# Merging the value projections of two middle head pairs into one 512-column pass, and reordering the gate projections of the differential-attention phase around it

A Trainium2 kernel in Tile, reviewed for correctness before it was run.

## The reference

~~~python
import math
import jax, jax.numpy as jnp
from jax import lax
import numpy as np
D_MODEL = 2048
BATCH = 1
SEQ = 512
DEPTH = 1
CHUNK = 64
PLE_DIM = 256
D_MIX = D_MODEL
RET_WIDTH = D_MIX // 2
DIFF_WIDTH = D_MIX - RET_WIDTH
RET_HEADS = 8
RET_DV = RET_WIDTH // RET_HEADS
RET_DK = RET_DV // 2
DIFF_HEADS = 8
DIFF_DV = DIFF_WIDTH // DIFF_HEADS
DIFF_DH = DIFF_DV // 2
Q_BLOCK = 128
ROPE_BASE = 10000.0
EPS = 1e-6
RET_Q_COLS = RET_HEADS * RET_DK
RET_K_COLS = RET_HEADS * RET_DK
RET_V_COLS = RET_WIDTH
RET_G_COLS = RET_WIDTH
DIFF_Q_COLS = DIFF_HEADS * 2 * DIFF_DH
DIFF_K_COLS = DIFF_HEADS * 2 * DIFF_DH
DIFF_V_COLS = DIFF_WIDTH
DIFF_G_COLS = DIFF_WIDTH
D_IN = RET_Q_COLS + RET_K_COLS + RET_V_COLS + RET_G_COLS + DIFF_Q_COLS + DIFF_K_COLS + DIFF_V_COLS + DIFF_G_COLS
kernel_name = 'hybrid_retention_diffattn_layer'
F32 = jnp.float32
def rmsnorm(t, g):
    tf = t.astype(F32)
    out = tf * lax.rsqrt(jnp.mean(tf * tf, axis=-1, keepdims=True) + EPS) * g.astype(F32)
    return out.astype(t.dtype)
def rope(t, cos, sin):
    half = t.shape[-1] // 2
    t1, t2 = t[..., :half], t[..., half:]
    c = cos[None, :, None, :]
    s = sin[None, :, None, :]
    return jnp.concatenate([t1 * c - t2 * s, t1 * s + t2 * c], axis=-1)
def retention(q, k, v):
    b, s = q.shape[:2]
    n = s // CHUNK
    log_g = jnp.log1p(-jnp.exp2(-5.0 - jnp.arange(RET_HEADS, dtype=F32)))
    idx = jnp.arange(CHUNK, dtype=F32)
    d_intra = jnp.exp(jnp.abs(idx[:, None] - idx[None, :])[None] * log_g[:, None, None])
    xi = jnp.exp((idx + 1.0)[None, :] * log_g[:, None])
    zeta = jnp.exp((CHUNK - 1.0 - idx)[None, :] * log_g[:, None])
    g_chunk = jnp.exp(CHUNK * log_g)
    qc = q.astype(F32).reshape(b, n, CHUNK, RET_HEADS, RET_DK)
    kc = k.astype(F32).reshape(b, n, CHUNK, RET_HEADS, RET_DK)
    vc = v.astype(F32).reshape(b, n, CHUNK, RET_HEADS, RET_DV)
    scores = jnp.einsum('bnihd,bnjhd->bnhij', qc, kc) * d_intra
    intra = jnp.einsum('bnhij,bnjhe->bnihe', scores, vc)
    kv = jnp.einsum('bnjhd,bnjhe,hj->nbhde', kc, vc, zeta)
    def step(state, kv_n):
        return state * g_chunk[None, :, None, None] + kv_n, state
    _, r_prev = lax.scan(step, jnp.zeros((b, RET_HEADS, RET_DK, RET_DV), F32), kv)
    cross = jnp.einsum('bnihd,nbhde->bnihe', qc, r_prev) * xi.T[None, None, :, :, None]
    return (intra + cross).reshape(b, s, RET_HEADS, RET_DV)
def diff_attention(q, k, v, lam):
    b, s = q.shape[:2]
    nb = s // Q_BLOCK
    scale = DIFF_DH ** -0.5
    key_chunk = jnp.arange(s) // CHUNK
    kf = k.astype(F32)
    vf = v.astype(F32)
    qb = (q.astype(F32) * scale).reshape(b, nb, Q_BLOCK, DIFF_HEADS, 2, DIFF_DH).transpose(1, 0, 2, 3, 4, 5)
    def block(args):
        q_blk, blk = args
        q_chunk = (blk * Q_BLOCK + jnp.arange(Q_BLOCK)) // CHUNK
        mask = key_chunk[None, :] <= q_chunk[:, None]
        sc = jnp.einsum('bqhcd,bkhcd->bhcqk', q_blk, kf)
        sc = jnp.where(mask, sc, -jnp.inf)
        pr = jax.nn.softmax(sc, axis=-1)
        attn = pr[:, :, 0] - lam * pr[:, :, 1]
        return jnp.einsum('bhqk,bkhe->bqhe', attn, vf)
    out = lax.map(block, (qb, jnp.arange(nb)))
    return out.transpose(1, 0, 2, 3, 4).reshape(b, s, DIFF_HEADS, DIFF_DV)
def setup_inputs(seed: int = 0) -> dict:
    key = jax.random.key(seed)
    ks = jax.random.split(key, 20)
    nrm = lambda k_, shape: jax.random.normal(k_, shape, F32)
    return {
        'x': nrm(ks[0], (BATCH, SEQ, D_MODEL)),
        'p': nrm(ks[1], (DEPTH, BATCH, SEQ, PLE_DIM)),
        'attn_norm': 1.0 + 0.01 * nrm(ks[2], (DEPTH, D_MODEL)),
        'w_in': nrm(ks[3], (DEPTH, D_MODEL, D_IN)) * D_MODEL ** -0.5,
        'ret_gn': 1.0 + 0.01 * nrm(ks[4], (DEPTH, RET_WIDTH)),
        'diff_qn': 1.0 + 0.01 * nrm(ks[5], (DEPTH, DIFF_DH)),
        'diff_kn': 1.0 + 0.01 * nrm(ks[6], (DEPTH, DIFF_DH)),
        'diff_lq1': 0.1 * nrm(ks[7], (DEPTH, DIFF_DH)),
        'diff_lk1': 0.1 * nrm(ks[8], (DEPTH, DIFF_DH)),
        'diff_lq2': 0.1 * nrm(ks[9], (DEPTH, DIFF_DH)),
        'diff_lk2': 0.1 * nrm(ks[10], (DEPTH, DIFF_DH)),
        'diff_subln': 1.0 + 0.01 * nrm(ks[11], (DEPTH, DIFF_DV)),
        'w_out': nrm(ks[12], (DEPTH, D_MIX, D_MODEL)) * D_MIX ** -0.5,
        'ple_norm': 1.0 + 0.01 * nrm(ks[13], (DEPTH, D_MODEL)),
        'w_ple_gate': nrm(ks[14], (DEPTH, D_MODEL, D_MODEL)) * D_MODEL ** -0.5,
        'w_ple_proj': nrm(ks[15], (DEPTH, PLE_DIM, D_MODEL)) * PLE_DIM ** -0.5,
    }
def reference(x, p, attn_norm, w_in, ret_gn, diff_qn, diff_kn, diff_lq1, diff_lk1, diff_lq2, diff_lk2, diff_subln, w_out, ple_norm, w_ple_gate, w_ple_proj):
    b, s, _ = x.shape
    pos = jnp.arange(s, dtype=F32)
    inv_freq = ROPE_BASE ** (-jnp.arange(RET_DK // 2, dtype=F32) / (RET_DK // 2))
    ang = pos[:, None] * inv_freq[None, :]
    cos, sin = jnp.cos(ang), jnp.sin(ang)
    o1 = RET_Q_COLS
    o2 = o1 + RET_K_COLS
    o3 = o2 + RET_V_COLS
    o4 = o3 + RET_G_COLS
    o5 = o4 + DIFF_Q_COLS
    o6 = o5 + DIFF_K_COLS
    o7 = o6 + DIFF_V_COLS
    h = x
    for i in range(DEPTH):
        u = rmsnorm(h, attn_norm[i])
        z = u @ w_in[i]
        rq, rk, rv, rg, dq, dk, dv, dg = jnp.split(z, [o1, o2, o3, o4, o5, o6, o7], axis=-1)
        rq = rope(rq.reshape(b, s, RET_HEADS, RET_DK).astype(F32), cos, sin)
        rk = rope(rk.reshape(b, s, RET_HEADS, RET_DK).astype(F32), cos, sin) * RET_DK ** -0.5
        ro = retention(rq, rk, rv.reshape(b, s, RET_HEADS, RET_DV))
        ro = rmsnorm(ro, ret_gn[i].reshape(RET_HEADS, RET_DV)).reshape(b, s, RET_WIDTH)
        ro = ro * jax.nn.silu(rg.astype(F32))
        lam_init = 0.8 - 0.6 * math.exp(-0.3 * i)
        lam = (jnp.exp(jnp.sum(diff_lq1[i].astype(F32) * diff_lk1[i].astype(F32)))
               - jnp.exp(jnp.sum(diff_lq2[i].astype(F32) * diff_lk2[i].astype(F32))) + lam_init)
        dq = rmsnorm(dq.reshape(b, s, DIFF_HEADS, 2, DIFF_DH), diff_qn[i])
        dk = rmsnorm(dk.reshape(b, s, DIFF_HEADS, 2, DIFF_DH), diff_kn[i])
        do = diff_attention(dq, dk, dv.reshape(b, s, DIFF_HEADS, DIFF_DV), lam)
        do = rmsnorm(do, diff_subln[i]) * (1.0 - lam_init)
        do = do.reshape(b, s, DIFF_WIDTH) * jax.nn.silu(dg.astype(F32))
        mixed = jnp.concatenate([ro, do], axis=-1).astype(h.dtype)
        h = h + mixed @ w_out[i]
        gate = jax.nn.sigmoid(rmsnorm(h, ple_norm[i]) @ w_ple_gate[i])
        h = h + gate * (p[i] @ w_ple_proj[i])
    return h
_first_inputs = setup_inputs
def setup_inputs(seed=0):
    import zlib
    import numpy as np
    out = dict(_first_inputs(seed))
    spreads = {}
    factors = {'attn_norm': 6.205,
     'ret_gn': 59.335,
     'diff_qn': 8.0,
     'diff_kn': 8.0,
     'diff_lq1': 29.584,
     'diff_lk1': 46.096,
     'diff_lq2': 29.401,
     'diff_lk2': 44.706,
     'diff_subln': 64.0,
     'ple_norm': 64.0,
     'p': 2.668,
     'w_ple_gate': 4.004,
     'w_ple_proj': 2.668}
    for name, (base, spread) in spreads.items():
        noise = np.random.default_rng([zlib.crc32(name.encode()), seed]).standard_normal(out[name].shape)
        drawn = base * np.exp(spread * noise) if base else spread * noise
        out[name] = __import__('jax').numpy.asarray(drawn.astype(out[name].dtype))
    for name, factor in factors.items():
        out[name] = (out[name] * factor).astype(out[name].dtype)
    return out
_narrow_inputs = setup_inputs
def setup_inputs(seed=0):
    out = dict(_narrow_inputs(seed))
    wider = {'attn_norm': 3.03, 'ret_gn': 6.46, 'ple_norm': 12.0, 'w_ple_gate': 3.29}
    for name, times in wider.items():
        mean = out[name].mean()
        out[name] = (mean + times * (out[name] - mean)).astype(out[name].dtype)
    return out
_drawn_inputs = setup_inputs
def setup_inputs(seed=0):
    import zlib
    import numpy as np
    out = dict(_drawn_inputs(seed))
    spreads = {}
    factors = {}
    for name, (base, spread) in spreads.items():
        noise = np.random.default_rng([zlib.crc32(name.encode()), seed]).standard_normal(out[name].shape)
        drawn = base * np.exp(spread * noise) if base else spread * noise
        out[name] = __import__('jax').numpy.asarray(drawn.astype(out[name].dtype))
    for name, factor in factors.items():
        out[name] = (out[name] * factor).astype(out[name].dtype)
    return out
~~~

## The kernel before

This version passed the check below.

~~~python
from collections import defaultdict
from contextlib import ExitStack
from functools import partial
import numpy as np
import concourse.bass as bass
import concourse.tile as tile
from concourse import mybir
from concourse.masks import make_identity
from concourse._compat import with_exitstack
F32 = mybir.dt.float32
F32R = mybir.dt.float32r
AF = mybir.ActivationFunctionType
ALU = mybir.AluOpType
AX = mybir.AxisListType
P = 128
S = 512
D = 2048
KB = D // P
EPS = 1e-6
CW = 256
OFF_RQ, OFF_RK, OFF_RV, OFF_RG = 0, 512, 1024, 2048
OFF_DQ, OFF_DK, OFF_DV, OFF_DG = 3072, 4096, 5120, 6144
NEG = -1.0e30
AHEAD = 600
WARM = 8
SCORES = ((7, 11, 15, 19), (9, 13, 17, 21))
TURNS = ((10, 14, 18, 22), (12, 16, 20, 24))
VALUES = (25, 29)
NORMS = (28, 32)
QK = (4, 6)
RET = (0, 2, 2, 5, 7, 4, 3)
NORM_SET = "natural_log_exp_and_others"
def f(ap):
    return ap.bitcast(F32)
@with_exitstack
def tile_layer(
    ctx: ExitStack,
    tc: tile.TileContext,
    xT: bass.AP,
    pT: bass.AP,
    w_in: bass.AP,
    w_out: bass.AP,
    w_gate: bass.AP,
    w_proj: bass.AP,
    cols: bass.AP,
    lams: bass.AP,
    cosT: bass.AP,
    sinT: bass.AP,
    decay: bass.AP,
    outT: bass.AP,
):
    nc = tc.nc
    PSUM = bass.MemoryType.PSUM
    const = ctx.enter_context(tc.tile_pool(name="const", bufs=1))
    upool = ctx.enter_context(tc.tile_pool(name="upool", bufs=1))
    wpool = ctx.enter_context(tc.tile_pool(name="wpool", bufs=4))
    onp = ctx.enter_context(tc.tile_pool(name="onp", bufs=1))
    tmp = ctx.enter_context(tc.tile_pool(name="tmp", bufs=2))
    small = ctx.enter_context(tc.tile_pool(name="small", bufs=4))
    ps = ctx.enter_context(tc.tile_pool(name="ps", bufs=1, space=PSUM))
    def bank(tag, bufs, name):
        return ps.tile([P, S], F32, tag=tag, name=name, bufs=bufs)
    nc.scalar.preload_act_table_set(NORM_SET)
    ident = const.tile([P, P], F32, name="ident")
    make_identity(nc, ident)
    ones = const.tile([P, P], F32R, name="ones")
    nc.vector.memset(f(ones), 1.0)
    bd = const.tile([P, P], F32R, name="bd")
    nc.vector.memset(f(bd), 0.0)
    nc.vector.memset(f(bd)[0:64, 0:64], 1.0)
    nc.vector.memset(f(bd)[64:128, 64:128], 1.0)
    ct = const.tile([P, 43], F32, name="ct")
    nc.sync.dma_start(ct, cols)
    g_attn, g_ple, g_ret = ct[:, 0:16], ct[:, 16:32], ct[:, 32:40]
    g_dk = ct[:, 41:42]
    eps1 = const.tile([P, 1], F32, name="eps1")
    nc.vector.memset(eps1, EPS)
    eps2 = const.tile([P, 1], F32, name="eps2")
    nc.vector.memset(eps2, 2 * EPS)
    g_dq = const.tile([P, 1], F32, name="g_dq")
    nc.vector.tensor_scalar(g_dq, ct[:, 40:41], 0.125, None, ALU.mult)
    g_sub = const.tile([P, 1], F32, name="g_sub")
    nc.vector.tensor_scalar(g_sub, ct[:, 42:43], 0.8, None, ALU.mult)
    def split(hi, lo, src, gain=None):
        if gain is None:
            nc.scalar.activation(hi, src, AF.Copy)
            nc.vector.tensor_tensor(lo, src, f(hi), ALU.subtract)
        else:
            nc.scalar.activation(hi, src, AF.Copy, scale=gain)
            nc.vector.scalar_tensor_tensor(lo, src, gain, f(hi), ALU.mult, ALU.subtract)
    def mm3(out, ah, al, bh, bl, start, stop):
        nc.tensor.matmul(out, lhsT=ah, rhs=bh, start=start, stop=False, skip_group_check=True)
        nc.tensor.matmul(out, lhsT=ah, rhs=bl, start=False, stop=False, skip_group_check=True)
        nc.tensor.matmul(out, lhsT=al, rhs=bh, start=False, stop=stop, skip_group_check=True)
    def wchunk(wd, n0, nk, name):
        wv = wd.rearrange("(kb p) n -> p kb n", p=P)
        for k0 in range(0, nk, 4):
            kn = min(4, nk - k0)
            with tc.high_priority(offset=AHEAD):
                raw = wpool.tile([P, 4, CW], F32, tag="wraw", name=f"wr_{name}_{k0}", bufs=2)
                nc.sync.dma_start(raw[:, :kn, :], wv[:, k0:k0 + kn, n0:n0 + CW])
            for s in range(0, kn, 2):
                with tc.high_priority(offset=AHEAD):
                    wh = wpool.tile([P, 2, CW], F32R, tag="whi", name=f"wh_{name}_{k0 + s}")
                    wl = wpool.tile([P, 2, CW], F32R, tag="wlo", name=f"wl_{name}_{k0 + s}")
                    split(wh, wl, raw[:, s:s + 2, :])
                yield k0 + s, wh, wl
    def fm_products(acc, k, nk, wh, wl, mh, ml):
        for j in range(2):
            c = slice(j * P, (j + 1) * P)
            mm3(acc[j], wh[:, c], wl[:, c], mh[k], ml[k], k == 0, k == nk - 1)
    u_hi, u_lo = [], []
    def v_products(acc, k, wh, wl):
        for t in range(4):
            c = slice(t * P, (t + 1) * P)
            o = acc[t // 2][:, (t % 2) * CW:(t % 2 + 1) * CW]
            mm3(o, u_hi[k][:, c], u_lo[k][:, c], wh, wl, k == 0 and t % 2 == 0, k == KB - 1)
    agenda = defaultdict(list)
    clock = [0]
    def after(n, *todo):
        agenda[clock[0] + n].extend(todo)
    def tick():
        clock[0] += 1
        for step in agenda.pop(clock[0], ()):
            step()
    def run(job):
        for _ in job:
            tick()
    def flush():
        while agenda:
            tick()
    def proj_fm(wd, n0, nk, mh, ml, name, done, tag=("acc", 4)):
        acc = [bank(*tag, f"acc_{name}_{j}") for j in range(2)]
        for k0, wh, wl in wchunk(wd, n0, nk, name):
            for s in range(2):
                fm_products(acc, k0 + s, nk, wh[:, s, :], wl[:, s, :], mh, ml)
            if k0 + 2 < nk:
                yield
        done(acc)
        yield
    def proj_v(n0, name, done, tag=("acc", 4)):
        acc = [bank(*tag, f"acc_{name}_{j}") for j in range(2)]
        for k0, wh, wl in wchunk(w_in, n0, KB, name):
            for s in range(2):
                v_products(acc, k0 + s, wh[:, s, :], wl[:, s, :])
            if k0 + 2 < KB:
                yield
        done(acc)
        yield
    rcol = const.tile([P, 4], F32, name="rcol")
    R1 = const.tile([P, S], F32, name="R1")
    def split_v(acc, pool, name):
        vh = pool.tile([P, 4, CW], F32R, tag="vh", name=f"vh_{name}")
        vl = pool.tile([P, 4, CW], F32R, tag="vl", name=f"vl_{name}")
        for t in range(4):
            o = acc[t // 2][:, (t % 2) * CW:(t % 2 + 1) * CW]
            split(vh[:, t, :], vl[:, t, :], o, rcol[:, t:t + 1])
        return vh, vl
    def rsqrt(y, z, ss, scale):
        nc.scalar.activation(y, ss, AF.Ln, scale=scale)
        nc.scalar.activation(y, y, AF.Exp, scale=-0.5)
        nc.scalar.activation(z, y, AF.Square)
        nc.vector.scalar_tensor_tensor(z, ss, -0.5 * scale, z, ALU.mult, ALU.mult)
    def row_norm(ssum):
        def rms_inv(out, src, a, y, z):
            nc.vector.tensor_scalar(a, src, 1.0 / D, EPS, ALU.mult, ALU.add)
            rsqrt(y, z, a, 1.0)
            nc.vector.scalar_tensor_tensor(out, z, 1.5, y, ALU.add, ALU.mult)
        sh = tmp.tile([P, S], F32R, tag="hi", name="s1h", bufs=1)
        sl = tmp.tile([P, S], F32R, tag="lo", name="s1l", bufs=1)
        split(sh, sl, ssum)
        pc = bank("tp", 1, "rc_ps")
        for t in range(4):
            c = slice(t * P, (t + 1) * P)
            nc.tensor.matmul(pc[:, 2 * t:2 * t + 2], lhsT=sh[:, c], rhs=ones[:, 0:2],
                             start=True, stop=False, skip_group_check=True)
            nc.tensor.matmul(pc[:, 2 * t:2 * t + 2], lhsT=sl[:, c], rhs=ones[:, 0:2],
                             start=False, stop=True, skip_group_check=True)
        pr = bank("o", 1, "r1_ps")
        nc.tensor.matmul(pr, lhsT=ones, rhs=sh, start=True, stop=False)
        nc.tensor.matmul(pr, lhsT=ones, rhs=sl, start=False, stop=True)
        rms_inv(rcol, pc[:, 0:8].rearrange("p (t two) -> p t two", two=2)[:, :, 0],
                *(small.tile([P, 4], F32, tag="sts", name=f"rc{i}") for i in range(3)))
        rms_inv(R1, pr, tmp.tile([P, S], F32, tag="t0", name="r1a"),
                tmp.tile([P, S], F32, tag="y", name="r1y", bufs=1),
                tmp.tile([P, S], F32, tag="sq", name="r1z"))
    def squares(src, eps, name, pool=tmp):
        sq = pool.tile([P, S], F32, tag="sq", name=f"sq_{name}", bufs=2)
        nc.scalar.activation(sq, src, AF.Square)
        sh = pool.tile([P, S], F32R, tag="hi", name=f"sqh_{name}", bufs=1)
        sl = pool.tile([P, S], F32R, tag="lo", name=f"sql_{name}", bufs=1)
        nc.scalar.activation(sh, sq, AF.Identity, bias=eps)
        nc.vector.scalar_tensor_tensor(sl, sq, eps, f(sh), ALU.add, ALU.subtract)
        return sq, sh, sl
    def squares2(src, eps2, name, pool):
        lo, hi = slice(0, 64), slice(64, P)
        sq = pool.tile([P, S], F32, tag="sq", name=f"sq_{name}", bufs=2)
        s2 = pool.tile([P, S], F32R, tag="hi", name=f"sqh_{name}", bufs=1)
        sb = pool.tile([P, S], F32, tag="sqb", name=f"sqb_{name}", bufs=1)
        nc.scalar.activation(sq[lo], src[lo], AF.Square)
        nc.scalar.activation(sb[lo], src[hi], AF.Square)
        nc.vector.tensor_tensor(sq[lo], sq[lo], sb[lo], ALU.add)
        nc.scalar.activation(s2[lo], sq[lo], AF.Identity, bias=eps2[lo])
        nc.vector.scalar_tensor_tensor(s2[hi], sq[lo], eps2[lo], f(s2)[lo], ALU.add, ALU.subtract)
        return sq, s2, None
    def normed(t, sq, sel, width, tag, name, cut=None):
        z, sh, sl = sq
        ss = bank(tag, 1, f"ss_{name}")
        nc.tensor.matmul(ss, lhsT=sel, rhs=sh, start=True, stop=sl is None)
        if sl is not None:
            nc.tensor.matmul(ss, lhsT=sel, rhs=sl, start=False, stop=True)
        y = tmp.tile([P, S], F32, tag="y", name=f"y_{name}", bufs=1)
        rsqrt(y, z, ss, 1.0 / width)
        if cut is not None:
            nc.vector.scalar_tensor_tensor(y, ss, cut, y, ALU.is_lt, ALU.mult)
        nc.vector.tensor_tensor(t, t, y, ALU.mult)
        nc.vector.scalar_tensor_tensor(t, z, 1.5, t, ALU.add, ALU.mult)
    with ExitStack() as st:
        xp = st.enter_context(tc.tile_pool(name="xp", bufs=1))
        ssum = xp.tile([P, S], F32, name="ssum")
        warm = bank("tp", 1, "warm")
        wide = xp.tile([P, S], F32R, name="wide")
        nc.vector.memset(f(wide), 1.0)
        for _ in range(WARM):
            nc.tensor.matmul(warm, lhsT=wide[:, :P], rhs=wide, start=True, stop=True)
        start = [[bank(*tag, f"acc_{name}0_{j}") for j in range(2)]
                 for tag, name in ((("acc", 4), "dv"), (("sc", 2), "dq"))]
        for k in range(KB):
            xt = xp.tile([P, S], F32, tag=f"xt{k}", name=f"xt{k}")
            nc.sync.dma_start(xt, xT[k * P:(k + 1) * P, :])
            if k % 2 == 0:
                raw, wh, wl = ([wpool.tile([P, 2, CW], dt, tag=tag, name=f"{tag}{i}_{k}", bufs=n)
                                for i in range(2)] for tag, dt, n in
                               (("wraw", F32, 2), ("whi", F32R, 4), ("wlo", F32R, 4)))
            for i, off in enumerate((OFF_DV, OFF_DQ)):
                nc.sync.dma_start(raw[i][:, k % 2, :], w_in[k * P:(k + 1) * P, off:off + CW])
            uh = upool.tile([P, S], F32R, tag=f"uh{k}", name=f"uh{k}")
            ul = upool.tile([P, S], F32R, tag=f"ul{k}", name=f"ul{k}")
            split(uh, ul, xt, g_attn[:, k:k + 1])
            u_hi.append(uh)
            u_lo.append(ul)
            for i in range(2):
                split(wh[i][:, k % 2, :], wl[i][:, k % 2, :], raw[i][:, k % 2, :])
            v_products(start[0], k, wh[0][:, k % 2, :], wl[0][:, k % 2, :])
            fm_products(start[1], k, KB, wh[1][:, k % 2, :], wl[1][:, k % 2, :], u_hi, u_lo)
            sq = ssum if k == 0 else tmp.tile([P, S], F32, tag="sq", name=f"xsq{k}")
            nc.scalar.activation(sq, xt, AF.Square)
            if k:
                nc.vector.tensor_tensor(ssum, ssum, sq, ALU.add)
        row_norm(ssum)
    lt = const.tile([P, 4, 64], F32, name="lt")
    nc.sync.dma_start(lt, lams)
    lsum = const.tile([P, 2], F32, name="lsum")
    lpr = const.tile([P, 2, 64], F32, name="lpr")
    nc.vector.tensor_tensor(lpr[:, 0, :], lt[:, 0, :], lt[:, 1, :], ALU.mult)
    nc.vector.tensor_tensor(lpr[:, 1, :], lt[:, 2, :], lt[:, 3, :], ALU.mult)
    nc.vector.tensor_reduce(lsum, lpr, AX.X, ALU.add)
    lexp = const.tile([P, 2], F32, name="lexp")
    nc.scalar.activation(lexp, lsum, AF.Exp)
    lam = const.tile([P, 1], F32, name="lam")
    nc.vector.tensor_tensor(lam, lexp[:, 0:1], lexp[:, 1:2], ALU.subtract)
    nc.vector.tensor_scalar(lam, lam, 0.2, None, ALU.add)
    coef = const.tile([P, 2], F32, name="coef")
    labs = const.tile([P, 1], F32, name="labs")
    nc.vector.scalar_tensor_tensor(labs, lam, -1.0, lam, ALU.mult, ALU.max)
    nc.vector.tensor_scalar(labs, labs, 1.0, None, ALU.max)
    nc.vector.reciprocal(coef[:, 0:1], labs)
    nc.vector.scalar_tensor_tensor(coef[:, 1:2], lam, -1.0, coef[:, 0:1], ALU.mult, ALU.mult)
    eps_d = const.tile([P, 1], F32, name="eps_d")
    nc.vector.tensor_scalar(eps_d, coef[:, 0:1], coef[:, 0:1], EPS, ALU.mult, ALU.mult)
    nc.vector.tensor_scalar(eps_d, eps_d, 2.0**-62, 2.0, ALU.max, ALU.mult)
    thr = const.tile([P, 1], F32, name="thr")
    nc.vector.tensor_scalar(thr, coef[:, 0:1], 0.5, 2.0**64, ALU.min, ALU.mult)
    nc.vector.tensor_scalar(thr, thr, thr, None, ALU.mult)
    def silus(acc, out, back):
        for j in range(2):
            nc.vector.tensor_tensor(out[j], acc[j], R1, ALU.mult)
        for j in range(2):
            ins = nc.scalar.activation(out[j], out[j], AF.Silu)
        if back:
            with tc.issue_after(ins.ins):
                nc.scalar.preload_act_table_set(NORM_SET)
    on_d = [onp.tile([P, S], F32, tag=f"ond{h}", name=f"ond{h}") for h in range(8)]
    A0, A1 = slice(0, 64), slice(64, 128)
    with ExitStack() as st:
        dp = st.enter_context(tc.tile_pool(name="dp", bufs=2))
        kz = [[dp.tile([P, S], F32R, tag=f"kz{j}{i}", name=f"kz{j}{i}", bufs=1) for i in range(2)]
              for j in range(2)]
        for pair in kz:
            for i, oth in enumerate((A1, A0)):
                nc.vector.memset(f(pair[i])[oth], 0.0)
        def stack_q(t, h):
            qa = dp.tile([P, S], F32R, tag="qa", name=f"qa{h}")
            qb = dp.tile([P, S], F32R, tag="qb", name=f"qb{h}")
            nc.scalar.activation(qa[A0], t[A0], AF.Copy, scale=g_dq[A0])
            nc.scalar.activation(qb[A1], t[A1], AF.Copy, scale=g_dq[A1])
            nc.vector.scalar_tensor_tensor(qa[A1], t[A0], g_dq[A0], f(qa)[A0], ALU.mult, ALU.subtract)
            nc.vector.scalar_tensor_tensor(qb[A0], t[A1], g_dq[A1], f(qb)[A1], ALU.mult, ALU.subtract)
            return qa, qb
        def stack_k(t, h):
            k0 = dp.tile([P, S], F32R, tag="k0", name=f"k0{h}")
            k1 = dp.tile([P, S], F32R, tag="k1", name=f"k1{h}")
            z0, z1 = kz[h % 2]
            nc.scalar.activation(k0[A0], t[A0], AF.Copy, scale=g_dk[A0])
            nc.scalar.activation(k1[A1], t[A1], AF.Copy, scale=g_dk[A1])
            nc.vector.tensor_copy(k0[A1], f(k0)[A0])
            nc.vector.tensor_copy(k1[A0], f(k1)[A1])
            nc.vector.scalar_tensor_tensor(z0[A0], t[A0], g_dk[A0], f(k0)[A0], ALU.mult, ALU.subtract)
            nc.vector.scalar_tensor_tensor(z1[A1], t[A1], g_dk[A1], f(k1)[A1], ALU.mult, ALU.subtract)
            return k0, k1
        def diff_steps(h, pair):
            own = {}
            j = h % 2
            def scores(b):
                qa, qb = pair["q", j]
                k0, k1 = pair["k", j]
                L = (b + 1) * P
                c = slice(b * P, (b + 1) * P)
                sts = small.tile([P, 4], F32, tag="sts", name=f"sts{h}_{b}")
                pt = [dp.tile([P, S], F32, tag=f"p{i}", name=f"p{i}_{h}_{b}") for i in range(2)]
                for i, (qs, ks) in enumerate(((qa, k0), (qb, k1))):
                    sc = bank("sc", 2, f"sc{h}_{b}_{i}")[:, :L]
                    nc.tensor.matmul(sc, lhsT=qs[:, c], rhs=ks[:, :L], start=True, stop=False)
                    nc.tensor.matmul(sc, lhsT=qs[:, c], rhs=kz[j][i][:, :L], start=False, stop=True)
                    nc.vector.memset(sc[A0, L - 64:L], NEG)
                    nc.vector.tensor_reduce(sts[:, i:i + 1], sc, AX.X, ALU.max, negate=True)
                    nc.scalar.activation(pt[i][:, :L], sc, AF.Exp, bias=sts[:, i:i + 1],
                                         accum_out=sts[:, 2 + i:3 + i])
                rs = small.tile([P, 2], F32, tag="rs", name=f"rs{h}_{b}")
                nc.vector.reciprocal(rs, sts[:, 2:4])
                nc.vector.tensor_tensor(rs, rs, coef, ALU.mult)
                nc.scalar.activation(pt[0][:, :L], pt[0][:, :L], AF.Copy, scale=rs[:, 0:1])
                nc.vector.scalar_tensor_tensor(pt[0][:, :L], pt[1][:, :L], rs[:, 1:2], pt[0][:, :L],
                                               ALU.mult, ALU.add)
                own[b] = pt[0]
            def turn(b):
                if b == 0:
                    own["ath"] = dp.tile([P, 13 * P], F32R, tag="ath", name=f"ath{h}")
                    own["atl"] = dp.tile([P, 13 * P], F32R, tag="atl", name=f"atl{h}")
                L = (b + 1) * P
                tr = bank("tp", 1, f"tr{h}_{b}")
                for kb in range(b + 1):
                    nc.tensor.transpose(tr[:, kb * P:(kb + 1) * P], own[b][:, kb * P:(kb + 1) * P], ident)
                trv = tr[:, :L].rearrange("p (k q) -> p k q", q=P)
                hv, lv = (own[n].rearrange("p (x q) -> p x q", q=P)[:, b:b + 3 * b + 1:3, :]
                          for n in ("ath", "atl"))
                split(hv, lv, trv)
            def values():
                vh, vl = pair["v"]
                o = bank("o", 1, f"od{h}")
                hc = slice(j * P, (j + 1) * P)
                for kb in range(4):
                    c = slice((kb * 3 + kb) * P, (kb * 3 + 4) * P)
                    mm3(o[:, kb * P:], vh[:, kb, hc], vl[:, kb, hc], own["ath"][:, c], own["atl"][:, c],
                        kb == 0, kb == 3)
                own["o"] = dp.tile([P, S], F32, tag="ot", name=f"ot{h}", bufs=1)
                nc.scalar.activation(own["o"], o, AF.Copy)
                own["sq"] = squares2(own["o"], eps_d, f"d{h}", dp)
            def norm():
                normed(own["o"], own["sq"], ones, P, ("tp", "o")[j], f"d{h}", cut=thr)
                nc.vector.scalar_tensor_tensor(on_d[h], own["o"], g_sub, on_d[h], ALU.mult, ALU.mult)
            return scores, turn, values, norm
        def pair_jobs(hp):
            pair = {}
            def v_done(acc):
                pair["v"] = split_v(acc, dp, f"dv{hp}")
            def qk_done(which, stack):
                def done(acc):
                    pre = []
                    for j in range(2):
                        t = tmp.tile([P, S], F32, tag="t0", name=f"t0_{which}{hp}_{j}")
                        nc.vector.tensor_tensor(t, acc[j], R1, ALU.mult)
                        pre.append(t)
                    sqs = [squares(pre[0], eps1, f"{which}{hp}_0")]
                    def step(j):
                        if j:
                            sqs.append(squares(pre[1], eps1, f"{which}{hp}_1"))
                        normed(pre[j], sqs[j], bd, 64, ("tp", "o")[j], f"{which}{hp}_{j}")
                        pair[which, j] = stack(pre[j], 2 * hp + j)
                    after(QK[0], lambda: step(0))
                    after(QK[1], lambda: step(1))
                    if which == "k":
                        queue_heads()
                return done
            def queue_heads():
                for j, (s, t, v, n) in enumerate((diff_steps(2 * hp + j, pair) for j in range(2))):
                    for b in range(4):
                        after(SCORES[j][b], partial(s, b))
                        after(TURNS[j][b], partial(t, b))
                    after(VALUES[j], v)
                    after(NORMS[j], n)
            return v_done, qk_done("q", stack_q), qk_done("k", stack_k)
        for hp in range(4):
            v_done, q_done, k_done = pair_jobs(hp)
            if hp == 0:
                v_done(start[0])
                q_done(start[1])
            else:
                run(proj_fm(w_in, OFF_DQ + hp * CW, KB, u_hi, u_lo, f"dq{hp}", q_done))
            run(proj_fm(w_in, OFF_DK + hp * CW, KB, u_hi, u_lo, f"dk{hp}", k_done))
            if hp:
                run(proj_v(OFF_DV + hp * CW, f"dv{hp}", v_done))
            run(proj_fm(w_in, OFF_DG + hp * CW, KB, u_hi, u_lo, f"dg{hp}",
                        lambda acc, hp=hp: silus(acc, [on_d[2 * hp + j] for j in range(2)], True)))
        ahead = []
        for off, name in ((OFF_RQ, "rq0"), (OFF_RK, "rk0")):
            run(proj_fm(w_in, off, KB, u_hi, u_lo, name, ahead.append))
        run(proj_v(OFF_RV, "rv0", ahead.append, ("sc", 2)))
        flush()
    onr_pool = ctx.enter_context(tc.tile_pool(name="onr", bufs=1))
    on_r = [onr_pool.tile([P, S], F32, tag=f"onr{h}", name=f"onr{h}") for h in range(8)]
    with ExitStack() as st:
        rp = st.enter_context(tc.tile_pool(name="rp", bufs=2))
        rc = st.enter_context(tc.tile_pool(name="rc", bufs=1))
        cr = rc.tile([P, S], F32, name="cr")
        sr = rc.tile([P, S], F32, name="sr")
        nc.sync.dma_start(cr, cosT)
        nc.sync.dma_start(sr, sinT)
        nc.vector.tensor_tensor(cr, cr, R1, ALU.mult)
        nc.vector.tensor_tensor(sr, sr, R1, ALU.mult)
        def rope(acc, name):
            zs = tmp.tile([P, S], F32, tag="sq", name=f"zs_{name}")
            t = tmp.tile([P, S], F32, tag="t0", name=f"rt_{name}")
            for a in range(4):
                b = a ^ 1
                nc.scalar.activation(zs[32 * a:32 * a + 32], acc[32 * b:32 * b + 32], AF.Copy)
            nc.vector.tensor_tensor(t, acc, cr, ALU.mult)
            nc.vector.tensor_tensor(zs, zs, sr, ALU.mult)
            nc.vector.tensor_tensor(t, t, zs, ALU.add)
            return t
        def ret_steps(h, qkv):
            own = {}
            (qd, qz), ks = qkv["q", h], qkv["k", h]
            vh, vl = qkv["v"]
            hc = slice((h % 2) * P, (h % 2 + 1) * P)
            def scores(k0):
                if k0 == 0:
                    own["dec"] = rp.tile([P, S], F32, tag="dec", name=f"dec{h}")
                    nc.sync.dma_start(own["dec"], decay[h])
                for kb in (k0, k0 + 1):
                    N = S - kb * P
                    c = slice(kb * P, (kb + 1) * P)
                    sc = bank("sc", 2, f"rs{h}_{kb}")
                    nc.tensor.matmul(sc[:, :N], lhsT=ks[:, c], rhs=qd[:, kb * P:], start=True, stop=False)
                    nc.tensor.matmul(sc[:, :N], lhsT=ks[:, c], rhs=qz[:, kb * P:], start=False, stop=True)
                    sf = rp.tile([P, S], F32, tag="sf", name=f"sf{h}_{kb}")
                    sh = rp.tile([P, S], F32R, tag="sh", name=f"sh{h}_{kb}")
                    sl = rp.tile([P, S], F32R, tag="sl", name=f"sl{h}_{kb}")
                    nc.vector.tensor_tensor(sf[:, :N], sc[:, :N], own["dec"][:, :N], ALU.mult)
                    split(sh[:, :N], sl[:, :N], sf[:, :N])
                    own[kb] = sh, sl
            def values(k0):
                if k0 == 0:
                    own["o"] = bank("o", 1, f"or{h}")
                o = own["o"]
                for kb in (k0, k0 + 1):
                    N = S - kb * P
                    sh, sl = own[kb]
                    mm3(o[:, kb * P:], vh[:, kb, hc], vl[:, kb, hc], sh[:, :N], sl[:, :N], kb == 0, kb == 3)
                if k0:
                    nc.scalar.activation(on_r[h], o, AF.Copy)
                    own["sq"] = squares2(on_r[h], eps2, f"r{h}", rp)
            def norm():
                normed(on_r[h], own["sq"], ones, P, "tp", f"r{h}")
            return scores, values, norm
        due = [0]
        def queue_ret(h, qkv):
            s, v, n = ret_steps(h, qkv)
            due[0] = max(due[0], clock[0] + RET[6])
            for t, step in zip(RET, (partial(s, 0), partial(v, 0), partial(s, 2), partial(v, 2), n)):
                agenda[due[0] + t].append(step)
            due[0] += RET[5]
        for g in range(2):
            qkv = {}
            def q_done(acc, g=g, qkv=qkv):
                for j in range(2):
                    t = rope(acc[j], f"q{g}_{j}")
                    for i, (half, oth) in enumerate(((A0, A1), (A1, A0))):
                        qd = rc.tile([P, S], F32R, tag=f"qd{j}{i}", name=f"qd{g}_{j}{i}")
                        nc.scalar.activation(qd[half], t[half], AF.Copy)
                        nc.vector.tensor_copy(qd[oth], f(qd)[half])
                        qz = rc.tile([P, S], F32R, tag=f"qz{j}{i}", name=f"qz{g}_{j}{i}")
                        nc.gpsimd.memset(f(qz)[oth], 0.0)
                        nc.vector.tensor_tensor(qz[half], t[half], f(qd)[half], ALU.subtract)
                        qkv["q", 4 * g + 2 * j + i] = qd, qz
            def k_done(acc, g=g, qkv=qkv):
                for j in range(2):
                    t = rope(acc[j], f"k{g}_{j}")
                    for i, (half, oth) in enumerate(((A0, A1), (A1, A0))):
                        ks = rc.tile([P, S], F32R, tag=f"ks{j}{i}", name=f"ks{g}_{j}{i}")
                        nc.scalar.activation(ks[half], t[half], AF.Copy)
                        nc.vector.tensor_tensor(ks[oth], t[half], f(ks)[half], ALU.subtract)
                        qkv["k", 4 * g + 2 * j + i] = ks
            if g == 0:
                q_done(ahead[0])
                k_done(ahead[1])
            else:
                run(proj_fm(w_in, OFF_RQ + g * CW, KB, u_hi, u_lo, f"rq{g}", q_done))
                run(proj_fm(w_in, OFF_RK + g * CW, KB, u_hi, u_lo, f"rk{g}", k_done))
            for hp in range(2 * g, 2 * g + 2):
                def v_done(acc, hp=hp, qkv=qkv):
                    mine = {**qkv, "v": split_v(acc, rp, f"rv{hp}")}
                    queue_ret(2 * hp, mine)
                    queue_ret(2 * hp + 1, mine)
                if hp == 0:
                    v_done(ahead[2])
                else:
                    run(proj_v(OFF_RV + hp * CW, f"rv{hp}", v_done))
        ahead = []
        for i in range(2):
            run(proj_fm(w_in, OFF_RG + i * CW, KB, u_hi, u_lo, f"rg{i}", ahead.append))
        flush()
    mixp = ctx.enter_context(tc.tile_pool(name="mixp", bufs=1))
    m_hi, m_lo = ([mixp.tile([P, S], F32R, tag=f"{t}{b}", name=f"{t}{b}") for b in range(KB)]
                  for t in ("mh", "ml"))
    def gate(n, acc):
        g = [tmp.tile([P, S], F32, tag="t0", name=f"rg_{n}_{j}") for j in range(2)]
        silus(acc, g, False)
        for j in range(2):
            h = 2 * n + j
            nc.vector.scalar_tensor_tensor(g[j], on_r[h], g_ret[:, h:h + 1], g[j], ALU.mult, ALU.mult)
            split(m_hi[h], m_lo[h], g[j])
    for n in range(4):
        if n < 2:
            gate(n, ahead[n])
        else:
            run(proj_fm(w_in, OFF_RG + n * CW, KB, u_hi, u_lo, f"rg{n}", partial(gate, n)))
        for h in (2 * n, 2 * n + 1):
            split(m_hi[8 + h], m_lo[8 + h], on_d[h])
    h_hi, h_lo, h_sb = [], [], []
    ssum = mixp.tile([P, S], F32, name="ssum2")
    def residual(n, ao):
        for j in range(2):
            b = 2 * n + j
            pool, tag = (onp, f"ond{b}") if b < 8 else (onr_pool, f"onr{b - 8}")
            ht = pool.tile([P, S], F32, tag=tag, name=f"h{b}")
            nc.scalar.dma_start(ht, xT[b * P:(b + 1) * P, :])
            nc.vector.tensor_tensor(ht, ao[j], ht, ALU.add)
            hh = upool.tile([P, S], F32R, tag=f"uh{b}", name=f"hh{b}")
            hl = upool.tile([P, S], F32R, tag=f"ul{b}", name=f"hl{b}")
            split(hh, hl, ht, g_ple[:, b:b + 1])
            sq = ssum if b == 0 else tmp.tile([P, S], F32, tag="sq", name=f"hsq{b}")
            nc.scalar.activation(sq, ht, AF.Square)
            if b:
                nc.vector.tensor_tensor(ssum, ssum, sq, ALU.add)
            h_hi.append(hh)
            h_lo.append(hl)
            h_sb.append(ht)
    for n in range(8):
        run(proj_fm(w_out, n * CW, KB, m_hi, m_lo, f"o{n}", lambda acc, n=n: residual(n, acc)))
    p_hi, p_lo = [], []
    for k in range(2):
        pt = tmp.tile([P, S], F32, tag="t0", name=f"pt{k}")
        nc.scalar.dma_start(pt, pT[k * P:(k + 1) * P, :])
        ph = mixp.tile([P, S], F32R, tag=f"mh{8 + k}", name=f"ph{k}")
        pl = mixp.tile([P, S], F32R, tag=f"ml{8 + k}", name=f"pl{k}")
        split(ph, pl, pt)
        p_hi.append(ph)
        p_lo.append(pl)
    sh = tmp.tile([P, S], F32R, tag="hi", name="s2h", bufs=1)
    sl = tmp.tile([P, S], F32R, tag="lo", name="s2l", bufs=1)
    split(sh, sl, ssum)
    pr = bank("tp", 1, "r2_ps")
    nc.tensor.matmul(pr, lhsT=ones, rhs=sh, start=True, stop=False)
    nc.tensor.matmul(pr, lhsT=ones, rhs=sl, start=False, stop=True)
    a2 = tmp.tile([P, S], F32, tag="t0", name="a2")
    nc.vector.tensor_scalar(a2, pr, 1.0 / D, EPS, ALU.mult, ALU.add)
    y2 = tmp.tile([P, S], F32, tag="y", name="y2", bufs=1)
    z2 = tmp.tile([P, S], F32, tag="sq", name="z2")
    nc.scalar.preload_act_table_set(NORM_SET)
    rsqrt(y2, z2, a2, 1.0)
    nc.vector.scalar_tensor_tensor(R1, z2, 1.5, y2, ALU.add, ALU.mult)
    def ple(n, tags=(("sc", 2), ("sc", 2))):
        pp = [bank(*tags[j], f"pp{n}_{j}") for j in range(2)]
        for _, wh, wl in wchunk(w_proj, n * CW, 2, f"pp{n}"):
            for k in range(2):
                fm_products(pp, k, 2, wh[:, k, :], wl[:, k, :], p_hi, p_lo)
        return pp
    def output(b, ag, pp, c):
        n = c.stop - c.start
        g = tmp.tile([P, S], F32, tag="t0", name=f"fg{b}_{c.start}")[:, :n]
        nc.vector.tensor_tensor(g, ag, R1[:, c], ALU.mult)
        nc.scalar.activation(g, g, AF.Sigmoid)
        nc.vector.tensor_tensor(g, pp[:, c], g, ALU.mult)
        nc.vector.tensor_tensor(h_sb[b][:, c], h_sb[b][:, c], g, ALU.add)
        nc.sync.dma_start(outT[b * P:(b + 1) * P, c], h_sb[b][:, c])
    def outputs(n, ag):
        pp = ple(n)
        for j in range(2):
            output(2 * n + j, ag[j], pp[j], slice(0, S))
    for n in range(7):
        run(proj_fm(w_gate, n * CW, KB, h_hi, h_lo, f"pg{n}", partial(outputs, n)))
    pp = ple(7, (("tp", 1), ("o", 1)))
    wv = w_gate.rearrange("(kb p) n -> p kb n", p=P)
    with tc.high_priority(offset=AHEAD):
        last = []
        for k0 in range(0, KB, 4):
            raw = wpool.tile([P, 4, CW], F32, tag="wraw", name=f"wr_pg7_{k0}", bufs=2)
            nc.sync.dma_start(raw, wv[:, k0:k0 + 4, 7 * CW:8 * CW])
            for s in range(0, 4, 2):
                wh, wl = (mixp.tile([P, 2, CW], F32R, tag=f"{t}{(k0 + s) // 2}", name=f"{t}_pg7_{k0 + s}")
                          for t in ("mh", "ml"))
                split(wh, wl, raw[:, s:s + 2, :])
                last.extend((wh[:, i, :], wl[:, i, :]) for i in range(2))
    for b, c in ((14, slice(0, S)), (15, slice(0, S // 2)), (15, slice(S // 2, S))):
        n = c.stop - c.start
        w = slice((b - 14) * P, (b - 13) * P)
        ag = bank("acc", 4, f"acc_pg7_{b}_{c.start}")[:, :n]
        for k, (wh, wl) in enumerate(last):
            mm3(ag, wh[:, w], wl[:, w], h_hi[k][:, c], h_lo[k][:, c], k == 0, k == KB - 1)
        output(b, ag, pp[b - 14], c)
def _tables():
    pos = np.arange(S, dtype=np.float32)
    inv = np.float32(10000.0) ** (-np.arange(32, dtype=np.float32) / np.float32(32))
    ang = (pos[:, None] * inv[None, :].astype(np.float32)).astype(np.float32)
    cos, sin = np.cos(ang).T, np.sin(ang).T
    cosT = np.concatenate([cos, cos, cos, cos], 0).astype(np.float32)
    sinT = np.concatenate([-sin, sin, -sin, sin], 0).astype(np.float32)
    j = np.arange(P)[:, None]
    i = np.arange(S)[None, :]
    lg = np.log1p(-np.exp2(-5.0 - np.arange(8)))
    dec = np.exp(np.abs(i - j)[None] * lg[:, None, None]) * 64.0 ** -0.5
    dec = np.where((j // 64 <= i // 64)[None], dec, 0.0).astype(np.float32)
    return np.ascontiguousarray(cosT), np.ascontiguousarray(sinT), np.ascontiguousarray(dec)
def kernel(**inputs):
    import concourse.bacc as _bacc
    from concourse.bass_utils import run_bass_kernel_spmd as _run
    a = {n: np.asarray(v) for n, v in inputs.items()}
    def blocks(v):
        return v.reshape(-1, P).T
    def twice(v):
        return np.concatenate([v, v]).reshape(P, 1)
    cols = np.concatenate(
        [blocks(a["attn_norm"][0]), blocks(a["ple_norm"][0]), blocks(a["ret_gn"][0]),
         twice(a["diff_qn"][0]), twice(a["diff_kn"][0]), a["diff_subln"][0].reshape(P, 1)], 1)
    lams = np.stack([a["diff_lq1"][0], a["diff_lk1"][0], a["diff_lq2"][0], a["diff_lk2"][0]])
    lams = np.broadcast_to(lams[None], (P, 4, 64))
    cosT, sinT, dec = _tables()
    arrays = {
        "xT": a["x"][0].T, "pT": a["p"][0, 0].T, "w_in": a["w_in"][0], "w_out": a["w_out"][0],
        "w_gate": a["w_ple_gate"][0], "w_proj": a["w_ple_proj"][0],
        "cols": cols, "lams": lams, "cosT": cosT, "sinT": sinT, "decay": dec,
    }
    arrays = {n: np.ascontiguousarray(v) for n, v in arrays.items()}
    nc = _bacc.Bacc("TRN2", target_bir_lowering=False, num_devices=1)
    args = [
        nc.dram_tensor(n, v.shape, mybir.dt.from_np(v.dtype), kind="ExternalInput").ap()
        for n, v in arrays.items()
    ]
    args.append(nc.dram_tensor("outT", (D, S), F32, kind="ExternalOutput").ap())
    with tile.TileContext(nc) as tc:
        tile_layer(tc, *args)
    r = _run(nc, [arrays], core_ids=[0])
    return np.ascontiguousarray(r.results[0]["outT"].T).reshape(1, S, D)
~~~

## The change

The value projections of head pairs 1 and 2 are computed together, with 512 weight columns as the moving operand, so each stationary load of `u_hi`/`u_lo` serves twice as many columns. The pass uses all four "acc" banks, one per 128-position block, and handles its first and last two contraction blocks in two halves, so that banks are taken and given back in pairs. The gate projection of pair 1 moves ahead of its queries and keys to keep the tensor engine supplied and the step agenda aligned. Value tiles move from the per-pair dictionary into a shared `vals` table.

~~~diff
--- before.py
+++ after.py
@@ -104,8 +104,20 @@
                     wh = wpool.tile([P, 2, CW], F32R, tag="whi", name=f"wh_{name}_{k0 + s}")
                     wl = wpool.tile([P, 2, CW], F32R, tag="wlo", name=f"wl_{name}_{k0 + s}")
                     split(wh, wl, raw[:, s:s + 2, :])
                 yield k0 + s, wh, wl
+    def wide_chunk(n0, name):
+        wv = w_in.rearrange("(kb p) n -> p kb n", p=P)
+        for k0 in range(0, KB, 2):
+            with tc.high_priority(offset=AHEAD):
+                raw = wpool.tile([P, 2, S], F32, tag="wraw", name=f"wr_{name}_{k0}", bufs=2)
+                nc.sync.dma_start(raw, wv[:, k0:k0 + 2, n0:n0 + S])
+            for k in range(2):
+                with tc.high_priority(offset=AHEAD):
+                    wh = wpool.tile([P, S], F32R, tag="whi", name=f"wh_{name}_{k0 + k}")
+                    wl = wpool.tile([P, S], F32R, tag="wlo", name=f"wl_{name}_{k0 + k}")
+                    split(wh, wl, raw[:, k, :])
+                yield k0 + k, wh, wl
     def fm_products(acc, k, nk, wh, wl, mh, ml):
         for j in range(2):
             c = slice(j * P, (j + 1) * P)
             mm3(acc[j], wh[:, c], wl[:, c], mh[k], ml[k], k == 0, k == nk - 1)
@@ -114,8 +126,12 @@
         for t in range(4):
             c = slice(t * P, (t + 1) * P)
             o = acc[t // 2][:, (t % 2) * CW:(t % 2 + 1) * CW]
             mm3(o, u_hi[k][:, c], u_lo[k][:, c], wh, wl, k == 0 and t % 2 == 0, k == KB - 1)
+    def wide_products(acc, k, wh, wl, blocks):
+        for t in blocks:
+            c = slice(t * P, (t + 1) * P)
+            mm3(acc[t], u_hi[k][:, c], u_lo[k][:, c], wh, wl, k == 0, k == KB - 1)
     agenda = defaultdict(list)
     clock = [0]
     def after(n, *todo):
         agenda[clock[0] + n].extend(todo)
@@ -146,17 +162,41 @@
             if k0 + 2 < KB:
                 yield
         done(acc)
         yield
+    def proj_wide(n0, name, done):
+        acc = [bank("acc", 4, f"acc_{name}_{t}") for t in range(4)]
+        held = []
+        for k, wh, wl in wide_chunk(n0, name):
+            if k in (0, 1, KB - 2, KB - 1):
+                held.append((k, wh, wl))
+                if k % 2:
+                    for blocks in ((0, 1), (2, 3)):
+                        for one in held:
+                            wide_products(acc, *one, blocks)
+                        if k == KB - 1:
+                            done(acc, blocks)
+                        if blocks[0] == 0:
+                            yield
+                    held = []
+                else:
+                    continue
+            else:
+                wide_products(acc, k, wh, wl, range(4))
+            yield
     rcol = const.tile([P, 4], F32, name="rcol")
     R1 = const.tile([P, S], F32, name="R1")
-    def split_v(acc, pool, name):
-        vh = pool.tile([P, 4, CW], F32R, tag="vh", name=f"vh_{name}")
-        vl = pool.tile([P, 4, CW], F32R, tag="vl", name=f"vl_{name}")
+    def values_of(pool, name, n, bufs):
+        return [pool.tile([P, 4, n], F32R, tag=t, name=f"{t}_{name}", bufs=bufs) for t in ("vh", "vl")]
+    def split_v(v, acc):
         for t in range(4):
             o = acc[t // 2][:, (t % 2) * CW:(t % 2 + 1) * CW]
-            split(vh[:, t, :], vl[:, t, :], o, rcol[:, t:t + 1])
-        return vh, vl
+            split(v[0][:, t, :], v[1][:, t, :], o, rcol[:, t:t + 1])
+    def split_wide(vs, acc, blocks):
+        n = S // len(vs)
+        for t in blocks:
+            for i, v in enumerate(vs):
+                split(v[0][:, t, :], v[1][:, t, :], acc[t][:, i * n:(i + 1) * n], rcol[:, t:t + 1])
     def rsqrt(y, z, ss, scale):
         nc.scalar.activation(y, ss, AF.Ln, scale=scale)
         nc.scalar.activation(y, y, AF.Exp, scale=-0.5)
         nc.scalar.activation(z, y, AF.Square)
@@ -345,9 +385,9 @@
                 hv, lv = (own[n].rearrange("p (x q) -> p x q", q=P)[:, b:b + 3 * b + 1:3, :]
                           for n in ("ath", "atl"))
                 split(hv, lv, trv)
             def values():
-                vh, vl = pair["v"]
+                vh, vl = vals[h // 2]
                 o = bank("o", 1, f"od{h}")
                 hc = slice(j * P, (j + 1) * P)
                 for kb in range(4):
                     c = slice((kb * 3 + kb) * P, (kb * 3 + 4) * P)
@@ -362,9 +402,10 @@
             return scores, turn, values, norm
         def pair_jobs(hp):
             pair = {}
             def v_done(acc):
-                pair["v"] = split_v(acc, dp, f"dv{hp}")
+                vals[hp] = values_of(dp, f"dv{hp}", CW, 2)
+                split_v(vals[hp], acc)
             def qk_done(which, stack):
                 def done(acc):
                     pre = []
                     for j in range(2):
@@ -389,20 +430,30 @@
                         after(TURNS[j][b], partial(t, b))
                     after(VALUES[j], v)
                     after(NORMS[j], n)
             return v_done, qk_done("q", stack_q), qk_done("k", stack_k)
+        vals = {}
+        def wide_done(acc, blocks):
+            if blocks[0] == 0:
+                vals.update((hp, values_of(dp, f"dv{hp}", CW, 2)) for hp in (1, 2))
+            split_wide([vals[1], vals[2]], acc, blocks)
+        def gates(hp):
+            run(proj_fm(w_in, OFF_DG + hp * CW, KB, u_hi, u_lo, f"dg{hp}",
+                        lambda acc: silus(acc, [on_d[2 * hp + j] for j in range(2)], True)))
         for hp in range(4):
             v_done, q_done, k_done = pair_jobs(hp)
             if hp == 0:
                 v_done(start[0])
                 q_done(start[1])
             else:
                 run(proj_fm(w_in, OFF_DQ + hp * CW, KB, u_hi, u_lo, f"dq{hp}", q_done))
             run(proj_fm(w_in, OFF_DK + hp * CW, KB, u_hi, u_lo, f"dk{hp}", k_done))
-            if hp:
-                run(proj_v(OFF_DV + hp * CW, f"dv{hp}", v_done))
-            run(proj_fm(w_in, OFF_DG + hp * CW, KB, u_hi, u_lo, f"dg{hp}",
-                        lambda acc, hp=hp: silus(acc, [on_d[2 * hp + j] for j in range(2)], True)))
+            if hp == 1:
+                run(proj_wide(OFF_DV + CW, "dv1", wide_done))
+            elif hp == 3:
+                run(proj_v(OFF_DV + 3 * CW, "dv3", v_done))
+            for g in ((0, 1), (), (2,), (3,))[hp]:
+                gates(g)
         ahead = []
         for off, name in ((OFF_RQ, "rq0"), (OFF_RK, "rk0")):
             run(proj_fm(w_in, off, KB, u_hi, u_lo, name, ahead.append))
         run(proj_v(OFF_RV, "rv0", ahead.append, ("sc", 2)))
@@ -498,9 +549,10 @@
                 run(proj_fm(w_in, OFF_RQ + g * CW, KB, u_hi, u_lo, f"rq{g}", q_done))
                 run(proj_fm(w_in, OFF_RK + g * CW, KB, u_hi, u_lo, f"rk{g}", k_done))
             for hp in range(2 * g, 2 * g + 2):
                 def v_done(acc, hp=hp, qkv=qkv):
-                    mine = {**qkv, "v": split_v(acc, rp, f"rv{hp}")}
+                    mine = {**qkv, "v": values_of(rp, f"rv{hp}", CW, 2)}
+                    split_v(mine["v"], acc)
                     queue_ret(2 * hp, mine)
                     queue_ret(2 * hp + 1, mine)
                 if hp == 0:
                     v_done(ahead[2])
~~~

## The check

The check is the build for the chip, then a run in the instruction-level simulator with its race detector on. The run must end, and the outputs must be finite and agree with the reference within bounds. The ways it can end:

A. it passes
B. a data race: two accesses to the same memory (SBUF, PSUM or DRAM) that nothing orders, a PSUM bank conflict among them
C. a semaphore race: a wait that different increments can meet, or an increment or clear that is not ordered with a wait and can change what the wait sees
D. deadlock or hang: instructions wait on each other for ever, whether the build finds the cycle, the simulator stops, or the run times out
E. NaN or inf turns up in an output or on the way
F. wrong values: finite, but they differ from the reference by more than the check allows
G. a read of memory that was never written or still holds another tile's data, or an access out of bounds
H. the build refuses the kernel: no space, an operand or instruction that the hardware rules do not allow, or a check of the builder such as low-precision accumulation
I. the chip stops the program with an error

## The review, before the run

The greatest risk is the order of tile lifetimes. Steps fire at fixed ticks, so moving projections could make a tile need a slot whose last reader comes later in the code.

**Ticks.** `proj_fm` and `proj_v` take 8 ticks and call `done` after the seventh. In `proj_wide`, k=0,1 give 2 ticks, k=2..13 give 12, and k=14,15 give 2, so 16 in all.

| Job | Ticks | `done` at |
|---|---|---|
| dk0 | 0–8 | 7 |
| dg0, dg1 | 8–24 | 15, 23 |
| dq1, dk1 | 24–40 | 31, 39 |
| wide | 40–56 | 54 and 55 |
| dq2, dk2 | 56–72 | 63, 71 |
| dg2 | 72–80 | 79 |
| dq3, dk3 | 80–96 | 87, 95 |
| dv3, dg3 | 96–112 | 103, 111 |

The retention prefetch starts at 112, as before. Head steps start from 7, 39, 71 and 95.

**`vh`/`vl`, two slots.** This place deserves the least trust.
- `wide_done` claims two tiles at 54, while `vals[0]` holds one slot. Its readers run at 7+25=32 and 7+29=36, so both slots can be free.
- `vals[1]` is read at 64 and 68, after its last write at 55.
- `vals[2]` is read at 71+25=96 and 100.
- `vals[3]` is first written at 103. It clears the last `vals[2]` read by three ticks, so no slot wait points forward in program order.

**Other double-buffered tags.**
- `qa`/`qb` for pair 3 appear at 91 and 93. Pair 2's last scores run at 90 and 92, the same one-tick margin the old code had between pairs 0 and 1.
- `k0`/`k1` and `kz` for pair 3 are written at 99 and 101, also after those scores.
- `ath`/`atl` for pair 3 start at 105 and 107, after values at 96 and 100.
- `p0`/`p1` for pair 3 start at 102, after pair 2's last turn at 95.
- `ot` keeps its spacing: values +25, norm +28, next values +29.
- `t0` and tmp `hi`/`lo` are finished at `q_done`+6, and `k_done` comes at +7 for pair 0 and at +8 for the others. The wide pass uses no tmp tile.

**PSUM.** Banks are 4 acc + 2 sc + 1 tp + 1 o = 8, unchanged. The wide pass takes all four acc banks at 40; dk1's were read into `pre` inside `k_done` at 39. Both halves of `split_wide` are emitted before dq2 asks for banks at 56. Each `acc[t]` is one 512-column fp32 bank holding one group. It starts at `k == 0` and stops at `k == KB - 1`, so no start flag can clear another group. ACT and DVE both read halves of one bank in `split_wide`, as the passing `split_v` did, and Tile orders same-bank accesses.

**Weight tiles.** `[P, 2, S]` equals `[P, 4, CW]` in bytes, and `[P, S]` equals `[P, 2, CW]`, so the pools do not grow. `held` keeps at most two of four `whi`/`wlo` slots. The `yield` in `wide_chunk` lies outside `tc.high_priority`.

**Indices.** `OFF_DV + CW` plus 512 columns covers exactly pairs 1 and 2. `n = S // len(vs)` is 256, `i` picks the pair, and `t` picks both the position block and `rcol[:, t:t + 1]`. All four blocks of both pairs are written, so `values` reads nothing unwritten. Products for k=14 and 15 are issued for a half before its `done`.

**Closures.** `vals` exists before any step runs, `gates` binds its own `hp`, and the generator in `vals.update` has its own variable. Retention unpacks a two-element list where it had a tuple.

**Gates.** `on_d` is written by `silus` at 15, 23, 79 and 111. The first norms of the pairs run at 35, 67, 99 and 123, so the gate always precedes the multiply. The table preload still follows each Silu.

**Numerics.** The three products per k and the k order are the same as in `proj_v`; only the column width differs.

Chances: A 94%, B 1%, C 0.5%, D 2%, E 0.3%, F 1%, G 0.5%, H 0.5%, I 0.2%.

Forecast: A.

## The result

The version passed the check. It also gave the right result on a Trainium2 chip.

## An earlier try

An earlier version of this change read memory that it had not written, or went out of bounds:

~~~text
RuntimeError: Attempt to read data for sbuf tensor ond2_754 (id: 148) accessed memory that's uninitialized
~~~

From that version to this one:

~~~diff
--- before.py
+++ after.py
@@ -451,7 +451,7 @@
                 run(proj_wide(OFF_DV + CW, "dv1", wide_done))
             elif hp == 3:
                 run(proj_v(OFF_DV + 3 * CW, "dv3", v_done))
-            for g in ((0,), (), (1, 2), (3,))[hp]:
+            for g in ((0, 1), (), (2,), (3,))[hp]:
                 gates(g)
         ahead = []
         for off, name in ((OFF_RQ, "rq0"), (OFF_RK, "rk0")):
~~~

## Why

The heads' steps fire at fixed ticks after their keys are done, while gates, values and queries come from jobs placed by hand. The version holds because every job lands on the right side of the steps that need it.

**Gates before norms.** The norm step multiplies in place: `nc.vector.scalar_tensor_tensor(on_d[h], own["o"], g_sub, on_d[h], ALU.mult, ALU.mult)`. So `silus` must have written `on_d[h]` earlier in the code. Tile orders accesses as the code lists them; it cannot supply a write that comes later.

The earlier try decides this place. It had `((0,), (), (1, 2), (3,))[hp]`.

| Event for pair 1 | Earlier try | This version |
|---|---|---|
| dg1 job | 64–72 | 16–24 |
| `silus` writes `on_d[2]`, `on_d[3]` | 71 | 23 |
| dk1 `done` (base of the steps) | 31 | 39 |
| norms, base + 28 and + 32 | 59, 63 | 67, 71 |

In the earlier try the norm of head 2 came 12 ticks before its gate. The tool named `ond2_754`, the tile of the first head to reach that point. With `(0, 1)` the gate leads by 44 ticks. The other pairs' gates come at 15, 79 and 111, against first norms at 35, 99 and 123. The build had accepted the faulty order; the run refused the read.

**Value tiles.** `values_of(dp, f"dv{hp}", CW, 2)` gives two slots per tag, and `wide_done` now claims two tiles at once, at tick 54. `vals[0]` had its last reader at 36, so both slots are free. `vals[1]` is read at 64 and 68, `vals[2]` at 96 and 100. `vals[3]`, at 103, needs only the slot that `vals[1]` left after 68. Both halves of `split_wide` are in the code by tick 55, before the first read at 64.

**Accumulator banks.** The wide pass uses all four "acc" banks. Its first matmuls write `acc[0]` and `acc[1]`; `acc[2]` and `acc[3]` are first written a tick later, after the key accumulators were read into `pre` at 39. `done(acc, blocks)` reads the first pair out at 54, and dq2 first wants banks at 56.

**Start flags.** `v_products` packs two 256-column groups into one bank, hence `k == 0 and t % 2 == 0`. In `wide_products` each block fills a bank, so plain `k == 0` is right. Carrying the old condition over would have left the odd blocks with no matmul to clear the written-bits, so their first product could be added to an old sum.

**Columns.** `n = S // len(vs)` is 256, and `acc[t][:, i * n:(i + 1) * n]` gives the first half to pair 1 and the second to pair 2, as `OFF_DV + CW` requires.

**Tightest spacing between pairs.** `qa` for heads 6 and 7 is written at 91 and 93; the last scores of heads 4 and 5 are at 90 and 92. That is one tick each. What a job one tick shorter there would do was not run.

The evidence does not settle whether the change makes the kernel faster, or whether the earlier try had a further fault behind the one that stopped it. No run separates the slot, bank and flag arguments; they rest on the code and on the pass.

## On a chip

The check's race detector looks for PSUM bank conflicts, but in a simulator: the Trainium skill's PSUM page says that the chip does not arbitrate between two engines in one bank and quadrant but raises an error, and `split_wide` reads each `acc[t]` from both ScalarE and VectorE. Here a chip run also gave the right result, so no such collision showed in the run made; its speed is not shown.

## The review in hindsight

The forecast was right. The deciding step was the tick table, and above all its last use: "The first norms of the pairs run at 35, 67, 99 and 123, so the gate always precedes the multiply." Applied to the earlier try's gate order, the same table gives a gate at 71 against a norm at 59, which is the fault the tool reported on `ond2`.

Two points were weaker. The review named the `vh`/`vl` slots as the place of least trust and said that `vals[3]` "clears the last `vals[2]` read by three ticks". With two slots, `vals[3]` needs only the one that `vals[1]` gave up after tick 68, so the margin is 35 ticks. The gate order was the fragile place, and it was treated late and briefly.

The review also found the one-tick spacing of `qa`/`qb` but left it inside a list, although it is far tighter than the slots it singled out.

## What to carry to other kernels

When projections or other producers are reordered in a kernel whose consumers fire at fixed offsets, tabulate the tick of every producer's write and every consumer's first read, one row per trip, and compare them. Look first at tiles that are updated in place, since such an update needs an earlier write, and Tile keeps the order in which the code lists the accesses even when that order is wrong. When an accumulation group changes from half a bank to a whole bank, derive its start flag again, because a start matmul clears the written-bits of the whole bank in the quadrants it writes.
